# A change to a kernel

A Trainium2 kernel in raw Bass. Each change is traced through the code before it is run; then its result is given, and at the end why.

## The inputs

From the reference program:

~~~python
D_MODEL = 1024
BATCH = 1
SEQ = 256
DEPTH = 2
GRID_W = 64
CTX_LEN = 256
EPS = 1e-6
N_MOD = 6
MLA_HEADS = 8
MLA_Q_RANK = 384
MLA_KV_RANK = 256
MLA_NOPE = 64
MLA_ROPE = 32
MLA_QK = MLA_NOPE + MLA_ROPE
MLA_V = 64
MLA_WIDTH = MLA_HEADS * MLA_V
ROPE_THETA = 10000.0
Q_BLOCK = 128
HY_WIDTH = 256
HY_SHORT = 3
HY_BANDS = 16
HY_EMB = 1 + 2 * HY_BANDS
HY_HIDDEN = 64
HY_DIRS = 2
GM_WIDTH = 256
GM_CHUNK = 128
GM_GROUPS = 4
GM_GROUP_W = GM_WIDTH // GM_GROUPS
N_BRANCH = 3
OFF_Q = 0
OFF_KV = OFF_Q + MLA_Q_RANK
OFF_KR = OFF_KV + MLA_KV_RANK
OFF_HY = OFF_KR + MLA_ROPE
OFF_GM = OFF_HY + 3 * HY_WIDTH
OFF_GT = OFF_GM + 2 * GM_WIDTH
IN_W = OFF_GT + N_BRANCH * D_MODEL
N_EXPERTS = 16
N_GROUPS = 4
EXP_PER_GROUP = N_EXPERTS // N_GROUPS
TOP_K = 2
D_EXPERT = 512
kernel_name = "hybrid_mla_hyena_gmlp_moe_dit"
~~~

The reference program's inputs, by name, type and shape:

~~~text
x: float32 [1, 256, 1024]
c: float32 [1, 1024]
ctx: float32 [1, 256, 1024]
c_ctx: float32 [1024]
w_mod: float32 [2, 1024, 6144]
b_mod: float32 [2, 6144]
norm1_g: float32 [2, 1024]
norm2_g: float32 [2, 1024]
w_in: float32 [2, 1024, 5024]
g_qa: float32 [2, 384]
w_uq: float32 [2, 384, 768]
g_kva: float32 [2, 256]
w_ukv: float32 [2, 256, 1024]
g_qn: float32 [2, 96]
g_kn: float32 [2, 96]
hy_conv_w: float32 [2, 3, 768]
hy_conv_b: float32 [2, 768]
hy_w1: float32 [2, 33, 64]
hy_b1: float32 [2, 64]
hy_w2: float32 [2, 64, 64]
hy_b2: float32 [2, 64]
hy_w3: float32 [2, 64, 512]
hy_b3: float32 [2, 512]
hy_freq: float32 [2, 64]
hy_decay: float32 [2, 2, 256]
hy_bias: float32 [2, 256]
gm_norm_g: float32 [2, 256]
gm_ws: float32 [2, 4, 128, 128]
gm_bs: float32 [2, 4, 128]
w_pa: float32 [2, 512, 1024]
w_pb: float32 [2, 256, 1024]
w_pc: float32 [2, 256, 1024]
w_out: float32 [2, 1024, 1024]
router_w: float32 [1024, 16]
router_b: float32 [16]
moe_w_gate: float32 [2, 16, 1024, 512]
moe_w_up: float32 [2, 16, 1024, 512]
moe_w_down: float32 [2, 16, 512, 1024]
~~~

## The kernel

This version passes the check below. Parts that the changes do not touch are left out, as marked.

~~~python
from contextlib import ExitStack
import numpy as np
import concourse.bass as bass
from concourse import mybir
F32 = mybir.dt.float32
BF16 = mybir.dt.bfloat16
ALU = mybir.AluOpType
ACT = mybir.ActivationFunctionType
AX = mybir.AxisListType
P = 128
D = 1024
KD = D // P
# ... lines 13 to 18 left out
HEADS, NOPE, ROPE, VD = 8, 64, 32, 64
# ... lines 20 to 23 left out
EMB = 1 + 2 * BANDS
HID = 64
GM = 256
GROUPS = 4
OFF_KV = QR
OFF_HY = QR + KVR + ROPE
OFF_GM = OFF_HY + 3 * HY
OFF_GT = OFF_GM + 2 * GM
NE, FE = 16, 512
KF = FE // P
# ... lines 34 to 40 stand in the diff
MORE = 2 * T // SLOTS - 1
TABLES = {}
_at = 0
for _name, _n in (("groups", 4), ("experts", NE), ("iota", SLOTS), ("limit", SPARE), ("row", SPARE),
                  ("expert_of", SPARE), ("count", MORE)):
    TABLES[_name] = (_at, _at + _n)
    _at += _n
NTABLE = _at
ROUND = 12582912.0
TWO_PI_HI = 6.28125
TWO_PI_LO = float(np.float32(2 * np.pi - 6.28125))
COLS = {}
_at = 0
for _name, _n in (("g1", 16), ("g2", 16), ("bmod", 96), ("gqa", 3), ("gkva", 2), ("gqn", 1), ("gkn", 1),
                  ("convw", 18), ("convb", 6), ("hybias", 2), ("gmg", 2), ("b1", 1), ("b2", 1), ("freq", 1)):
    COLS[_name] = (_at, _at + _n)
    _at += _n
NCOLS = _at
FW = 2 * HID + 2 * HY
MIX_UNITS = ["q", "kv", "uq", "ukv", "hy0", "hy1", "hy2", "gm", "p0", "gt00", "gt01", "gt02",
             "p1", "gt10", "gt11", "gt12", "out0", "out1"]
# ... lines 62 to 69 stand in the diff
    ctx = ExitStack()
    with ctx:
        def sb(name, shape, dt=F32):
            return ctx.enter_context(nc.sbuf_tensor(name, shape, dt))
        stage = sb("stage", [P, RING, UNIT])
        whi = sb("whi", [P, RING, UNIT], BF16)
        wlo = sb("wlo", [P, RING, UNIT], BF16)
        xT = sb("xT", [P, KD, T])
        h = sb("h", [P, KD, 2, T], BF16)
        cos_s = sb("cos_s", [P, 2, 256])
        sin_s = sb("sin_s", [P, 2, 256])
        ident = sb("ident", [P, P])
        ones = sb("ones", [P, P])
        rope = sb("rope", [QK, 2, LX])
        rot = sb("rot", [QK, QK])
        rw = sb("rw", [P, KD, NE])
        rb = sb("rb", [P, NE])
        tables = sb("tables", [P, NTABLE])
# ... lines 88 to 93 stand in the diff
        bs = sb("bs", [1, GROUPS * P])
        kfilt = sb("kfilt", [P, DEPTH, 2, 2, HY])
        small = sb("small", [P, 64])
        arena = sb("arena", [P, 52 * 256])
        ps = [ctx.enter_context(nc.psum_tensor(f"bank{i}", [P, 512], F32)) for i in range(8)]
        def kb(a, b):
            return arena[:, a * 256:b * 256]
        def pair(a, n):
            return kb(a, a + 2 * n).bitcast(BF16).rearrange("p (c s t) -> p c s t", c=n, s=2)
        def f32v(a, b, **dims):
# ... lines 104 to 127 left out
        he = kb(16, 20).bitcast(BF16).rearrange("p (k s t) -> p k s t", k=KD, s=2)
# ... lines 129 to 145 left out
        def sem_of(kind):
            if kind not in sems:
                sems[kind] = ctx.enter_context(nc.semaphore(kind))
            return sems[kind]
        def now(kind, *which, by=1):
            counts[kind] = counts.get(kind, 0) + by
            assert (kind, *which) not in found, (kind, which)
            found[(kind, *which)] = counts[kind]
            return sem_of(kind), by
        def after(kind, *which):
            if known is None:
                return sem_of(kind), 1
# ... lines 158 to 164 stand in the diff
            return SEQ.index(("mix", i)) if i < NMIX else NMOD + i
        def mix_unit(l, i):
            return l * NSPLIT + i, dma_unit(l, where(i))
        def expert_unit(l, e, i):
            return l * NSPLIT + NMIX + 2 * e + i, dma_unit(l, NMOD + NMIX + 3 * e + i)
        def col(l, name):
            a, b = COLS[name]
            return cols[:, l, a:b]
        def unit_source(l, name):
# ... lines 174 to 178 left out
            if name == "uq":
                return [(0, 3 * HEADS * QK, ins["w_uq"][l], 3)]
            if name == "ukv":
                return [(0, 2 * HEADS * (NOPE + VD), ins["w_ukv"][l], 2)]
# ... lines 183 to 185 left out
            if name == "gm":
                return [(0, UNIT, w[:, OFF_GM:OFF_GT], 8)]
# ... lines 188 to 191 left out
            if name[:2] == "gt":
                a = OFF_GT + D * int(name[3]) + 512 * int(name[2])
                return [(0, UNIT, w[:, a:a + 512], 8)]
            return [(0, UNIT, ins["w_out"][l][:, 512 * int(name[3]):512 * int(name[3]) + 512], 8)]
        def unit_width(l, name):
            return max(b for _, b, _, _ in unit_source(l, name))
        block = ctx.enter_context(nc.Block())
        def spare_loaded(l):
            return sem_of(f"spare_loaded{l}")
        def spare_pe(l):
            return sem_of(f"spare_tensor{l}")
        def spare_act(l):
            return sem_of(f"spare_scalar{l}")
        def spare_dve(l):
            return sem_of(f"spare_vector{l}")
# ... lines 207 to 209 left out
        X = {k: sem_of("expert_" + k) for k in (
# ... lines 211 to 214 left out
            a, b = TABLES[name]
            return tables[:, a:b]
        @block.sync
        def _(sp):
            for l in range(DEPTH):
                def mod_source(g):
                    return ins["w_mod"][l].rearrange("(k p) (g n) -> g p k n", p=P, n=512)[g]
                for p, (kind, i) in enumerate(SEQ):
                    n = dma_unit(l, p)
# ... lines 224 to 230 stand in the diff
                        sp.dma_start(stage[:, n % RING, :].rearrange("p (k n) -> p k n", k=8),
                                     mod_source(i)).then_inc(s_stage[n % RING], 16)
                        continue
                    name = MIX_UNITS[i]
                    parts = unit_source(l, name)
                    for j, (a, b, src, k) in enumerate(parts):
                        ins_ = sp.dma_start(stage[:, n % RING, a:b].rearrange("p (k n) -> p k n", k=k),
                                            src.rearrange("(k p) n -> p k n", p=P))
                        ins_.then_inc(s_stage[n % RING], 16)
# ... lines 240 to 242 left out
                def fetch_expert(e, i, w, k):
                    if isinstance(e, int) and e == 0:
                        sp.wait_ge(s_lo, su0 + i - RING + 1)
                    elif i == 2:
                        sp.wait_ge(X["down_mm"], reached(l, e, 2, -1))
                    else:
                        sp.wait_ge(s_lo, e * 2 + (su0 + i - 1))
                    src = w[e] if isinstance(e, int) else w[bass.ds(e, 1)].rearrange("a p k n -> (a p) k n")
                    sp.dma_start(stage[:, i, :].rearrange("p (k n) -> p k n", k=k), src).then_inc(s_stage[i], 16)
# ... lines 252 to 256 left out
                with sp.Fori(2, NE) as e:
# ... lines 258 to 261 left out
                sp.wait_ge(s_lo, su0 + 2 * NE)
                sp.wait_ge(X["down_mm"], reached(l, NE - 1, 2, 1))
                sp.wait_ge(*after("spare_listed", l))
                with sp.Fori(0, MORE) as j:
                    row = sp.value_load(spare_list[0:1, bass.ds(j, 1)], min_val=0, max_val=SPARE + NE - 1)
                    e = sp.value_load(spare_list[0:1, bass.ds(j + MORE, 1)], min_val=0, max_val=NE - 1)
                    with sp.If(row > 0):
                        sp.wait_ge(spare_dve(l), j * SPARE_DVE + 1)
                        for i, (w, k) in enumerate(((gate, 8), (up, 8), (down, 4))):
                            sp.dma_start(stage[:, i, :].rearrange("p (k n) -> p k n", k=k),
                                         w[bass.ds(e, 1)].rearrange("a p k n -> (a p) k n")).then_inc(spare_loaded(l), 16)
                sp.wait_ge(*after("moe_added", l))
            for k in range(KD):
                if k % 4 == 0:
                    sp.wait_ge(*after("moe_added", DEPTH - 1))
                    sp.dma_start(out[:, k:k + 4, :], xT[:, k:k + 4, 0:LX]).then_inc(*now("stored", k, by=16))
            sp.wait_ge(*after("stored", 4))
        def landed(l, i):
            n = dma_unit(l, i)
            total = 0
            for m in range(n % RING, n + 1, RING):
                kind, j = SEQ[m % (NMOD + NMIX + NEXP)] if m % (NMOD + NMIX + NEXP) < len(SEQ) else ("expert", 0)
                parts = 3 if kind == "mix" and MIX_UNITS[j][0] == "p" else 1
                total += 16 * parts
            return s_stage[n % RING], total
        @block.gpsimd
        def _(pool):
            for k, (dst, src) in enumerate(((cT[:], ins["cT"]), (cols[:], ins["cols"]),
                                            (ident[:], ins["ident"]), (ones[:], ins["ones"]))):
                pool.dma_start(dst, src).then_inc(*now("small_loaded", k, by=16))
            pool.wait_ge(*after("small_loaded", 3))
# ... lines 293 to 312 left out
        def _(pe):
            def mm(o, a, b, start, stop):
                return nc.tensor.matmul(o, a, b, start=start, stop=stop)
            def mm3(o, w, act, first, last):
                mm(o, w[0], act[0], first, False)
                mm(o, w[0], act[1], False, False)
                return mm(o, w[1], act[0], False, last)
            def weights(slot, k, kn, a, b, base=0):
                w = kn
                return (whi[:, slot, base + k * w + a:base + k * w + b], wlo[:, slot, base + k * w + a:base + k * w + b])
            def project(o, slot, width, a, b, n, hn=None, nk=8, base=0, act=None):
                act = h if act is None else act
                for k in range(nk):
                    last = mm3(o, weights(slot, k, width, a, b, base), (act[:, k, 0, 0:n], act[:, k, 1, 0:n]),
# ... lines 327 to 341 stand in the diff
            pe.wait_ge(*after("filter_loaded", 0, 5))
            for l in range(DEPTH):
                def modulate(g, half):
                    modulation(0, g, 2 * half)
                    modulation(0, g, 2 * half + 1)
                if l > 0:
                    pe.wait_ge(*after("filter_loaded", l, 5))
                mm(ps[0][0:HID, 0:256], fw[0:EMB, 0:HID], zT[0:EMB, 0:256], True, True).then_inc(*now("filt_mm", l, 0))
                modulate(2 * l, 0)
# ... lines 351 to 374 left out
            for l in range(DEPTH):
                n = T if l == 0 else LX
                if l > 0:
                    pe.wait_ge(*after("moe_added", l - 1))
# ... lines 379 to 381 left out
                def norm_sum(which):
                    m = T if which == 0 else n
                    for k in range(KD):
# ... lines 385 to 387 left out
                        mm(ps[1][:, 0:m], ones[:], sq[:, k % 2, 0:m], k == 0, k == KD - 1).then_inc(*now("x_summed", l, which, k))
                norm_sum(0)
                for k in range(KD):
                    pe.wait_ge(*after("h_ready", l, 0, k))
                def unit(i):
                    su, _ = mix_unit(l, i)
                    pe.wait_ge(s_lo, su + 1)
                    return i % RING
# ... lines 396 to 399 left out
                last.then_inc(s_used, 1)
# ... lines 401 to 405 left out
                for k in range(8):
                    last = mm3(o, weights(s, k, KVR + ROPE, KVR, KVR + ROPE), (h[:, k, 0, 0:T], h[:, k, 1, 0:T]), k == 0, k == 7)
                last.then_inc(s_used, 1)
# ... lines 409 to 417 left out
                for tc in range(4):
                    b = 2 + tc
                    for k in range(2):
                        v = [w[:, skv, k * 1024:k * 1024 + 1024].rearrange("p (h c) -> p h c", h=HEADS)[:, :, NOPE:NOPE + VD]
                             for w in (whi, wlo)]
# ... lines 423 to 427 left out
                def heads_project(i):
# ... lines 429 to 434 left out
                    for k in range(3):
                        last = mm3(ps[0][0:QK, 0:n], weights(sq_, k, HEADS * QK, i * QK, i * QK + QK),
                                   (qn[:, k, 0, 0:n], qn[:, k, 1, 0:n]), k == 0, k == 2)
                    last.then_inc(*now("q_mm", l, i))
                    for k in range(2):
                        last = mm3(ps[1][0:NOPE, 0:T], weights(skv, k, 1024, i * P, i * P + NOPE),
# ... lines 441 to 471 left out
                def turn(i, t):
# ... lines 473 to 477 left out
                    elif l == 0:
# ... lines 479 to 494 left out
                for i in range(HEADS + 1):
                    if i < HEADS:
# ... lines 497 to 500 left out
                    if i < HEADS:
                        heads_sum(i)
                    if i < HEADS and i == 0:
# ... lines 504 to 506 left out
                    if i > 0:
                        turn(i - 1, 0)
                        if i < HEADS:
                            if i > 1:
                                pe.wait_ge(*after("a_done", l, (i - 1) * (len(tiles) // 2) - 1))
                            for m in range(MOD_BEFORE):
                                modulation(l, 4 + i, m)
                        turn(i - 1, 1)
                        if i < HEADS:
                            for m in range(MOD_BEFORE, 4):
# ... lines 517 to 521 left out
                    if i < HEADS:
# ... lines 523 to 527 left out
                    if i == HEADS - 1:
                        mm(ps[2][0:1, 0:1], ones[:, 0:1], ones[:, 0:1], True, True).then_inc(s_used, 1)
                        mm(ps[2][0:1, 0:1], ones[:, 0:1], ones[:, 0:1], True, True).then_inc(s_used, 1)
                for c in range(6):
                    if c % 2 == 0:
                        s = unit(4 + c // 2)
                    pe.wait_ge(*(after("pad_copied", l, c - 2) if c >= 2 else after("k_roped", l, HEADS - 1)))
                    last = project(ps[c % 2][:, 0:n], s, 256, (c % 2) * P, (c % 2) * P + P, n)
                    last.then_inc(*now("hy_mm", l, c))
                    if c % 2:
                        mm(ps[2][0:1, 0:1], ones[:, 0:1], ones[:, 0:1], True, True).then_inc(s_used, 1)
                s = unit(7)
                pe.wait_ge(*after("a_done", l, HEADS * (len(tiles) // 2) - 1))
# ... lines 541 to 544 left out
                mm(ps[2][0:1, 0:1], ones[:, 0:1], ones[:, 0:1], True, True).then_inc(s_used, 1)
# ... lines 546 to 605 left out
                for half in range(2):
                    s = unit(8 + 4 * half)
                    if half == 0:
                        pe.wait_ge(*after("a_done", l, HEADS * (len(tiles) // 2) - 1))
# ... lines 610 to 619 left out
                    mm(ps[4][0:1, 0:1], ones[:, 0:1], ones[:, 0:1], True, True).then_inc(s_used, 1)
                    for b in range(3):
# ... lines 622 to 626 left out
                        mm(ps[4][0:1, 0:1], ones[:, 0:1], ones[:, 0:1], True, True).then_inc(s_used, 1)
                for half in range(2):
                    s = unit(16 + half)
                    for j in range(4):
                        c = 4 * half + j
                        pe.wait_ge(*(after("merge_evac", l, chunk - 4) if c < 4 else after("x_mixed", l, c - 4)))
                        for k in range(8):
# ... lines 634 to 636 left out
                            last = mm3(ps[chunk % 4][:, 0:n], weights(s, k, 512, j * P, j * P + P),
# ... lines 638 to 640 left out
                    mm(ps[4][0:1, 0:1], ones[:, 0:1], ones[:, 0:1], True, True).then_inc(s_used, 1)
                norm_sum(1)
                pe.wait_ge(*after("x_mixed", l, 7))
                for k in range(KD):
                    pe.wait_ge(*after("hf_ready", l, k))
                    mm(ps[0][0:NE, 0:n], rw[:, k, :], hf[:, k % 2, 0:n], k == 0, k == KD - 1).then_inc(*now("logits", l, k))
# ... lines 647 to 681 left out
                def expert_in(slot, bank):
                    for m in range(KF):
                        last = project(ps[bank][:, m * P:m * P + P], slot, FE, m * P, m * P + P, P, act=he)
                    return last
                def down_product(half):
                    for k in range(KF):
                        last = mm(ps[4 + half][:, :], hid[:, k * P:k * P + P],
                                  stage[:, 2, k * D + 512 * half:k * D + 512 * half + 512], k == 0, k == KF - 1)
# ... lines 690 to 693 left out
                def gather(e, off):
                    pe.wait_ge(X["tokens_chosen"], reached(l, e, 1, off))
                    for k in range(KD):
# ... lines 697 to 725 left out
                down_base = landed(l, NMOD + NMIX + 2)[1]
# ... lines 727 to 733 left out
                for i in range(2 * NE // 16):
                    mm(ps[0][0:1, 0:1], ones[:, 0:1], ones[:, 0:1], True, True).then_inc(s_used, 16)
                for c in range(KD):
                    scatter(NE - 1, 0, c)
                pe.wait_ge(*after("spare_listed", l))
                with pe.Fori(0, MORE) as j:
                    row = pe.value_load(spare_list[0:1, bass.ds(j, 1)], min_val=0, max_val=SPARE + NE - 1)
                    e = pe.value_load(spare_list[0:1, bass.ds(j + MORE, 1)], min_val=0, max_val=NE - 1)
                    with pe.If(row > 0):
                        pe.wait_ge(spare_dve(l), j * SPARE_DVE + 2)
                        for k in range(KD):
# ... lines 745 to 751 left out
                        pe.wait_ge(spare_dve(l), j * SPARE_DVE + 7)
                        pe.wait_ge(spare_loaded(l), j * 48 + 48)
                        down_product(0)
                        down_product(1).then_inc(spare_pe(l), 1)
                        pe.wait_ge(spare_dve(l), j * SPARE_DVE + 8)
                        for c in range(KD):
                            last = scatter_mm(c, c)
                        last.then_inc(spare_pe(l), 1)
        @block.scalar
# ... lines 761 to 784 stand in the diff
                for c in range(2):
                    act.wait_ge(*after("filt_k", l, c))
                    f(ksq[:, c, :], kf[:, c, :], ACT.Square).then_inc(*now("filt_sq", l, c))
                act.wait_ge(*after("filt_eps", l))
                f(krs[:, :], krs[:, :], ACT.Sqrt).then_inc(*now("filt_root", l))
            for l in range(DEPTH):
                n = T if l == 0 else LX
                def squares(which):
                    m = T if which == 0 else n
                    for k in range(KD):
# ... lines 795 to 798 left out
                        elif which == 0 and k == 0:
                            act.wait_ge(*after("moe_added", l - 1))
                        elif which == 1:
                            act.wait_ge(*after("x_mixed", l, k))
                            if k == 0:
                                act.wait_ge(*after("y_ready", l, 7))
                        if k >= 2:
                            act.wait_ge(*after("x_summed", l, which, k - 2))
                        f(sq[:, k % 2, 0:m], xT[:, k, 0:m], ACT.Square).then_inc(*now("x_squared", l, which, k))
# ... lines 808 to 814 stand in the diff
                    act.wait_ge(*after("q_low", l, 2 if m == 2 else m))
                    if m == 0:
                        act.wait_ge(*after("h_ready", l, 0, 7))
                    if m == 2:
                        act.wait_ge(*after("q_low_sum", l, 0))
                    f(pq[:, m, 0:n], ps[2 + m][:, 0:n], ACT.Copy).then_inc(*now("q_low_copied", l, m))
                    act.wait_ge(*after("q_low_copied", l, m))
                    f(tmp[:, m % 2, 0:n], pq[:, m, 0:n], ACT.Square).then_inc(*now("q_low_sq", l, m))
                split(l, 2)
                for m in range(2):
                    act.wait_ge(*after("kv_low", l, m))
                    act.wait_ge(*after("q_low_sum", l, 1 + m))
                    f(pkv[:, m, :], ps[5 + m][:, :], ACT.Copy).then_inc(*now("kv_low_copied", l, m))
                    act.wait_ge(*after("kv_low_copied", l, m))
                    f(tmp[:, (m + 1) % 2, :], pkv[:, m, :], ACT.Square).then_inc(*now("kv_low_sq", l, m))
                act.wait_ge(*after("kv_low", l, 2))
                f(kr[NOPE:QK, :], ps[7][NOPE:QK, :], ACT.Copy).then_inc(*now("kr_copied", l))
                act.wait_ge(*after("q_low_sum", l, 2))
                f(rq[:, 0, 0:n], ps[0][:, 0:n], ACT.Sqrt, bias=small[:, 60:61], scale=1.0 / QR).then_inc(*now("q_low_root", l))
                act.wait_ge(*after("kv_low_sum", l, 1))
                f(rq[:, 1, :], ps[1][:, :], ACT.Sqrt, bias=small[:, 60:61], scale=1.0 / KVR).then_inc(*now("kv_low_root", l))
                split(l, 3)
# ... lines 837 to 843 stand in the diff
                    act.wait_ge(*after("q_mm", l, i))
                    if i == 0:
                        act.wait_ge(*after("qn_ready", l))
                        act.wait_ge(*after("kvn_ready", l))
                    if i >= 2:
                        act.wait_ge(*after("scores", l, (i - 1) * ntile - 1))
                    f(qh[0:QK, b, 0:n], ps[0][0:QK, 0:n], ACT.Copy).then_inc(*now("q_copied", l, i))
                    act.wait_ge(*after("k_mm", l, i))
                    f(kh[0:NOPE, b, :], ps[1][0:NOPE, :], ACT.Copy).then_inc(*now("k_copied", l, i))
                    act.wait_ge(*after("kr_copied", l))
                    f(kh[NOPE:QK, b, :], kr[NOPE:QK, :], ACT.Copy).then_inc(*now("kr_placed", l, i))
# ... lines 855 to 870 left out
                def exps(i, t):
# ... lines 872 to 876 left out
                    elif seq == 0:
# ... lines 878 to 881 left out
                def turned(i, t):
                    seq = i * ntile + t
                    nk = 4 if t < 2 else 2
                    act.wait_ge(*after("prob_turn", l, seq))
                    if t % 2 == 0:
                        if seq > 0:
                            act.wait_ge(*after("pv", l, seq // 2 - 1))
                    f(pT[:, 0:nk, (t % 2) * P:(t % 2) * P + P],
                      ps[6][:, 0:nk * P].rearrange("p (c q) -> p c q", c=nk), ACT.Copy).then_inc(*now("prob_turned", l, seq))
                for i in range(HEADS + 1):
                    if i < HEADS:
                        head_copies(i)
                    if i > 0:
                        exps(i - 1, 0)
                        exps(i - 1, 1)
                    if i < HEADS:
                        head_roots(i)
                    if i > 0:
                        turned(i - 1, 0)
                        turned(i - 1, 1)
# ... lines 902 to 909 stand in the diff
                    act.wait_ge(*after("hy_mm", l, c))
                    if c >= 2:
                        act.wait_ge(*after("conv_done", l, c - 2))
                    else:
                        act.wait_ge(*after("pads_zero", l))
                    f(pad[:, c % 2, 0:n // 256, 1:257], ps[c % 2][:, 0:n].rearrange("p (s t) -> p s t", t=256),
                      ACT.Copy).then_inc(*now("pad_copied", l, c))
                    if c == 1:
                        split(l, 7)
                    if c == 3:
                        split(l, 8)
                    if c == 5:
                        split(l, 9)
                for st in range(n // 256):
                    act.wait_ge(*after("u_turned", l, st))
                    f(uR, ps[2][:, :].rearrange("p (c t) -> p c t", c=2), ACT.Copy).then_inc(*now("uR_copied", l, st))
# ... lines 926 to 928 left out
                    f(U[:, 0], ps[0][:, :].rearrange("p (f c) -> p f c", f=2), ACT.Copy)
                    f(U[:, 1], ps[1][:, :].rearrange("p (f c) -> p f c", f=2), ACT.Copy).then_inc(*now("U_copied", l, st))
# ... lines 931 to 939 left out
                for tc in range(n // P):
                    act.wait_ge(*after("gv_turned", l, tc))
                    f(vR[:, tc, :], ps[(1, 2)[tc % 2]][:, 0:256], ACT.Copy).then_inc(*now("vR_copied", l, tc))
                chunk = 0
                for half in range(2):
                    for b in range(3):
                        for j in range(4):
# ... lines 947 to 949 left out
                            f(br[:, b, j, 0:n], ps[chunk % 4][:, 0:n], ACT.Copy).then_inc(*now("merge_evac", l, chunk))
                            chunk += 1
                    for b in range(3):
                        split(l, 10 + 4 * half + b)
# ... lines 954 to 960 left out
                    split(l, 13 + 4 * half)
                split(l, 18)
                squares(1)
                split(l, 19)
                for q in range(n // P * 4):
# ... lines 966 to 969 left out
                    f(hR[:, tc, sd, 512 * half:512 * half + 512], ps[4 + q % 4][:, :], ACT.Copy).then_inc(*now("tokens_copied", l, q))
# ... lines 971 to 974 left out
                base = [landed(l, NMOD + NMIX + i)[1] for i in range(2)]
                def split_expert(e, i, off):
                    act.wait_ge(s_stage[i], e * 16 + (base[i] + 16 * off))
                    if isinstance(e, int) and e + off == 0:
                        act.wait_ge(s_used, su0 + i - RING + 1)
# ... lines 980 to 982 left out
                    f(whi[:, i, :], stage[:, i, :], ACT.Copy).then_inc(s_hi, 1)
                def input_hi(half):
                    return f(he[:, 4 * half:4 * half + 4, 0, :], ps[half][:, :].rearrange("p (k t) -> p k t", k=4), ACT.Copy)
# ... lines 986 to 991 left out
                def expert(e, last_one=False):
                    act.wait_ge(X["gate_mm"], reached(l, e, KF, KF - 1))
                    f(sg, ps[2][:, :], ACT.Silu).then_inc(X["gate_silu"], 1)
# ... lines 995 to 997 left out
                    f(selT[:, 0:n], ps[4][:, 0:n], ACT.Copy).then_inc(X["choice_copied"], 1)
# ... lines 999 to 1011 left out
                with act.Fori(0, MORE) as j:
                    row = act.value_load(spare_list[0:1, bass.ds(j, 1)], min_val=0, max_val=SPARE + NE - 1)
                    with act.If(row > 0):
                        for i in range(2):
                            act.wait_ge(spare_loaded(l), j * 48 + 48)
                            f(whi[:, i, :], stage[:, i, :], ACT.Copy).then_inc(spare_act(l), 1)
# ... lines 1018 to 1021 left out
                        f(selT[:, 0:n], ps[4][:, 0:n], ACT.Copy).then_inc(spare_act(l), 1)
                        act.wait_ge(spare_pe(l), j * SPARE_PE + 3)
                        f(sg, ps[2][:, :], ACT.Silu).then_inc(spare_act(l), 1)
# ... lines 1025 to 1028 left out
        def _(dve):
            chain = sem_of("vector_step")
# ... lines 1031 to 1035 left out
            def tt(o, a, b, op):
                return nc.vector.tensor_tensor(o, a, b, op)
# ... lines 1038 to 1040 left out
                return nc.vector.tensor_scalar(o, a, s1, s2, op0, op1)
            def stt(o, a, s, b, op0, op1):
                return nc.vector.scalar_tensor_tensor(out=o, in0=a, scalar=s, in1=b, op0=op0, op1=op1)
            def split(l, i):
                if i < NMIX:
                    su, _ = mix_unit(l, i)
                    width = unit_width(l, MIX_UNITS[i])
                else:
                    su, _ = expert_unit(l, 0, i - NMIX)
                    width = UNIT
# ... lines 1051 to 1058 stand in the diff
                    if i == 0:
                        dve.wait_ge(*after("filter_loaded", l, 5))
                        if l > 0:
                            dve.wait_ge(*after("filt_spec", l - 1, 1))
                    else:
                        dve.wait_ge(*after("filt_sin", l, 0))
                    w = slice(0, HID)
                    bcol = col(l, "b1" if i == 0 else "b2")[w]
                    link(ts(fa[w, :], ps[0][w, 256 * i:256 * i + 256], bcol, col(l, "freq")[w], ALU.add, ALU.mult))
                    link(ts(fk[w, :], fa[w, :], float(1 / (2 * np.pi)), ROUND, ALU.mult, ALU.add))
                    link(ts(fk[w, :], fk[w, :], ROUND, None, ALU.subtract))
# ... lines 1070 to 1075 stand in the diff
                    dve.wait_ge(*after("filt_decay", l, c))
                    tt(kf[:, c, :], ps[2 + c][:, :], decay[:, c, :], ALU.mult).then_inc(*now("filt_k", l, c))
                dve.wait_ge(*after("filt_ssq", l))
                ts(krs[:, :], ps[0][:, 0:256], EPS, None, ALU.add).then_inc(*now("filt_eps", l))
                dve.wait_ge(*after("filt_root", l))
                link(nc.vector.reciprocal(krs[:, :], krs[:, :]))
                for c in range(2):
                    for d in range(2):
                        link(stt(kf[:, c, d * HY:d * HY + HY], kf[:, c, d * HY:d * HY + HY], 1.0 / 256, krs[:, :], ALU.mult, ALU.mult))
                link(ts(kf[0:1, 0, HY:2 * HY], kf[0:1, 0, HY:2 * HY], 0.0, None, ALU.mult))
                for c in range(2):
                    link(tt(kab[:, 0, c, :], kf[:, c, 0:HY], kf[:, c, HY:2 * HY], ALU.add))
                    last = tt(kab[:, 1, c, :], kf[:, c, HY:2 * HY], kf[:, c, 0:HY], ALU.subtract)
# ... lines 1089 to 1094 left out
                                          ).then_inc(*now("filt_copied", l, fch))
            for l in range(DEPTH):
                n = T if l == 0 else LX
                def modulated(part):
                    a, b = (0, 32) if part == 0 else (32, 96)
                    ab = COLS["bmod"][0]
                    dve.wait_ge(s_mod, l * NMOD + (4, NMOD)[part])
                    src = ps[1][:, a:b] if part == 0 else ps[7][:, 256 + a:256 + b]
                    tt(modc[:].rearrange("p a b -> p (a b)")[:, a:b], src, cols[:, l, ab + a:ab + b], ALU.add).then_inc(*now("mod_added", l, part))
                    dve.wait_ge(*after("mod_added", l, part))
# ... lines 1105 to 1110 stand in the diff
                    dve.wait_ge(*after("x_root", l, which))
                    link(nc.vector.reciprocal(rstd[:, 0:m], rstd[:, 0:m]))
                    for k in range(KD):
                        if which == 1 and k >= 2:
                            dve.wait_ge(*after("logits", l, k - 2))
                        link(tt(hf[:, k % 2, 0:m], xT[:, k, 0:m], rstd[:, 0:m], ALU.mult))
                        for st in range(m // 256):
                            c = slice(st * 256, st * 256 + 256)
                            last = ts(hf[:, k % 2, c], hf[:, k % 2, c], gs[:, which, k, st:st + 1],
                                      modc[:, 24 * which + k, st:st + 1], ALU.mult, ALU.add)
# ... lines 1121 to 1128 left out
                        tt(h[:, k, 1, 0:m], hf[:, k % 2, 0:m], h[:, k, 0, 0:m], ALU.subtract).then_inc(*now("h_ready", l, which, k))
                        dve.wait_ge(*after("h_ready", l, which, k))
                normed(0)
                split(l, 0)
                split(l, 1)
                split(l, 2)
                def low_norm(src, r, gname, dst, nk, m, done):
                    link(nc.vector.reciprocal(r, r))
                    for k in range(nk):
                        link(stt(src[:, k, 0:m], src[:, k, 0:m], col(l, gname)[:, k:k + 1], r, ALU.mult, ALU.mult))
                        link(nc.vector.tensor_copy(dst[:, k, 0, 0:m], src[:, k, 0:m]))
                        last = tt(dst[:, k, 1, 0:m], src[:, k, 0:m], dst[:, k, 0, 0:m], ALU.subtract)
                        if k < nk - 1:
                            link(last)
                    last.then_inc(*now(done, l))
                    dve.wait_ge(*after(done, l))
                dve.wait_ge(*after("q_low_root", l))
                dve.wait_ge(*after("q_low_copied", l, 2))
                low_norm(pq, rq[:, 0, 0:n], "gqa", qn, 3, n, "qn_ready")
# ... lines 1148 to 1154 stand in the diff
                    for which, (x, m, root, copied, g) in enumerate((
                            (qh, n, "q_root", "q_copied", "gqn"), (kh, T, "k_root", "kr_placed", "gkn"))):
                        dve.wait_ge(*after(root, l, i))
                        dve.wait_ge(*after(("q_squared", "k_squared")[which], l, i))
                        dve.wait_ge(*after(copied, l, i))
                        link(nc.vector.reciprocal(rq[0:QK, which, 0:m], rq[0:QK, which, 0:m]))
                        stt(x[0:QK, b, 0:m], x[0:QK, b, 0:m], col(l, g)[0:QK], rq[0:QK, which, 0:m],
                            ALU.mult, ALU.mult).then_inc(*now(("q_normed", "k_normed")[which], l, i))
                def head_ropes(i):
                    b = i % 2
# ... lines 1165 to 1188 left out
                def head_out(i, g):
# ... lines 1190 to 1194 left out
                    tt(aT[r, i // 2, 1, c], ps[7][r, 0:256], aT[r, i // 2, 0, c], ALU.subtract).then_inc(*now("a_done", l, seq))
                dve.wait_ge(*after("const_loaded", 9))
                for i in range(HEADS + 1):
# ... lines 1198 to 1202 left out
                    if i < HEADS:
                        head_norms(i)
                    if i > 0 and l == 0:
                        maxes(i - 1, 2)
                        maxes(i - 1, 3)
                    if i < HEADS:
                        pass
                    if i > 0:
                        head_out(i - 1, 0)
                    if i < HEADS:
                        head_ropes(i)
                    if i > 0 and l == 0:
# ... lines 1215 to 1220 stand in the diff
                ns = n // 256
                dve.wait_ge(*after("v_copied", l, 3))
                dve.wait_ge(*after("pv", l, HEADS * (ntile // 2) - 1))
                for b in range(2):
                    for e in (0, 257):
                        last = nc.vector.memset(pad[:, b, :, e:e + 1], 0.0)
                        if (b, e) != (1, 257):
                            link(last)
                last.then_inc(*now("pads_zero", l))
                cw, cbias = col(l, "convw"), col(l, "convb")
                for c in range(6):
# ... lines 1232 to 1238 left out
                    if c == 1:
                        split(l, 7)
                    if c == 3:
                        split(l, 8)
                    if c == 5:
                        split(l, 9)
                tt(z[:, 2:4, 0:n], z[:, 2:4, 0:n], z[:, 4:6, 0:n], ALU.mult).then_inc(*now("u_ready", l))
                for st in range(ns):
# ... lines 1247 to 1256 left out
                    tt(Y[:, 1], Y[:, 1], hyt[:, 1], ALU.subtract).then_inc(*now("Y_ready", l, st))
                    dve.wait_ge(*after("y_back", l, st))
                    dve.wait_ge(*after("u_ready", l))
                    for c in range(2):
# ... lines 1261 to 1264 left out
                        last = tt(bT[:, c, 1, cs], hyb[:, c, :], bT[:, c, 0, cs], ALU.subtract)
# ... lines 1266 to 1276 left out
                for c in range(2):
# ... lines 1278 to 1280 left out
                    tt(mT[:, c, 1, 0:n], gmt[:, c, 0:n], mT[:, c, 0, 0:n], ALU.subtract).then_inc(*now("m_done", l, c))
                chunk = 0
                for half in range(2):
                    y = ylo4 if half == 0 else yhi4
                    chunk += 12
                    for b in range(3):
                        split(l, 10 + 4 * half + b)
                        for j in range(4):
# ... lines 1289 to 1292 left out
                            if b == 2:
# ... lines 1294 to 1297 left out
                                tt(y[:, j, 1, 0:n], br[:, 0, j, 0:n], y[:, j, 0, 0:n], ALU.subtract).then_inc(*now("y_ready", l, 4 * half + j))
                    split(l, 13 + 4 * half)
                split(l, 18)
# ... lines 1301 to 1310 left out
                split(l, 19)
# ... lines 1312 to 1361 left out
                link(tt(rest, byexp, c3[:, :, :, 0], ALU.subtract))
                link(nc.vector.tensor_copy(c3[:, :, :, 1], rest))
                link(tt(rest, rest, c3[:, :, :, 1], ALU.subtract))
# ... lines 1365 to 1395 left out
                def split_expert(e, i, off):
                    dve.wait_ge(s_hi, e * 2 + (su0 + i + 2 * off + 1))
                    tt(wlo[:, i, :], stage[:, i, :], whi[:, i, :], ALU.subtract).then_inc(s_lo, 1)
# ... lines 1399 to 1401 left out
                def input_lo(half):
                    c = slice(4 * half, 4 * half + 4)
                    return tt(he[:, c, 1, :], ps[half][:, :].rearrange("p (k t) -> p k t", k=4), he[:, c, 0, :], ALU.subtract)
                def result_lo(half):
                    c = slice(512 * half, 512 * half + 512)
                    return stt(yR[:, 1, c], ps[4 + half][:, :], csum, yR[:, 0, c], ALU.mult, ALU.subtract)
# ... lines 1408 to 1419 left out
                def adds(e, off):
                    for c in range(KD):
# ... lines 1422 to 1454 left out
                with dve.Fori(0, MORE) as j:
                    row = dve.value_load(spare_list[0:1, bass.ds(j, 1)], min_val=0, max_val=SPARE + NE - 1)
                    with dve.If(row > 0):
                        choose(bass.ds(row * 4, nt)).then_inc(spare_dve(l), 1)
                        for i in range(2):
                            dve.wait_ge(spare_act(l), j * SPARE_ACT + (1 + i))
                            tt(wlo[:, i, :], stage[:, i, :], whi[:, i, :], ALU.subtract).then_inc(spare_dve(l), 1)
# ... lines 1462 to 1473 left out
                        for c in range(KD):
# ... lines 1475 to 1478 left out
                nc.vector.memset(small[:, 62:63], 0.0).then_inc(*now("moe_added", l))
# ... lines 1480 to 1514 left out
def host_layout(a):
# ... lines 1516 to 1548 left out
    return {
        "cT": c(np.stack([chunks(a["c"][0]), chunks(a["c_ctx"])], axis=-1)),
        "cols": cols, "fw": fw, "decay": c(a["hy_decay"].reshape(DEPTH, 2 * HY)),
        "xT": c(a["x"][0].T.reshape(KD, P, LX).transpose(1, 0, 2)),
        "ctxT": c(a["ctx"][0].T.reshape(KD, P, LC).transpose(1, 0, 2)),
        "rw": c(a["router_w"].reshape(KD, P, NE).transpose(1, 0, 2)),
# ... lines 1555 to 1559 left out
def kernel(**inputs):
# ... lines 1561 to 1566 left out
    def program(known):
# ... lines 1568 to 1570 left out
        out = nc.dram_tensor("out_xT", (P, KD, LX), F32, kind="ExternalOutput").ap()
# ... lines 1572 to 1577 left out
~~~

## The check

Each version is built for the chip and then run in the instruction-level simulator with its race detector on. The run must end, and the outputs must be finite and agree with the reference within bounds. A version can fail by a data race, a semaphore race, a deadlock, NaN or inf, wrong values, a read of memory that it has not written, or a refusal by the build. The simulator fills memory that was never written with NaN and refuses most reads of bytes that still belong to an earlier tile. The race detector takes semaphore waits and drains, with what follows from them, as order. Queue order serves between TensorE's matmuls and transposes, except in the row-tile case below; on another engine it does not order a compute instruction's write after an earlier compute instruction's read, whatever the distance. It also counts as data races, when nothing orders them, two engines on one PSUM bank and 32-partition quadrant, reads included; two matmuls from different row tiles of one tiling mode into one bank and quadrant; and two Pool instructions in which different Q7 cores both read or both write the same 16 partitions, the cores being counted from each operand's start partition. A wait on an engine's compute instruction covers its earlier compute instructions. Most reads of SBUF or PSUM bytes last written under another tensor's name are refused, padding included.

## Change 1, to the kernel above

~~~diff
--- before.py
+++ after.py
@@ -34,7 +34,7 @@
 SCALE = float(QK) ** -0.5
 UNIT = 4096
 RING = 3
-MOD_BEFORE = 3
+MOD_BEFORE = 4
 BIG = 1e30
 SLOTS = P
 SPARE = 3 * NE
@@ -62,8 +62,8 @@
 NMOD = 12
 NMIX = len(MIX_UNITS)
 NEXP = 3 * NE
-SEQ = ([("mod", g) for g in range(4)] + [("mix", i) for i in range(5)] + [("mod", g) for g in range(4, NMOD)]
-       + [("mix", i) for i in range(5, NMIX)])
+SEQ = ([("mod", g) for g in range(4)] + [("mix", i) for i in range(4)] + [("mod", g) for g in range(4, NMOD)]
+       + [("mix", i) for i in range(4, NMIX)])
 NSPLIT = NMIX + 2 * NE
 def build(nc, ins, out, known, dump=None):
     counts, found = {}, {}
@@ -88,6 +88,7 @@
         halves = sb("halves", [P, 3, P], BF16)
         cols = sb("cols", [P, DEPTH, NCOLS])
         cT = sb("cT", [P, KD, 2])
+        chl = sb("chl", [P, KD, 2, 2], BF16)
         modc = sb("modc", [P, 48, 2])
         gs = sb("gs", [P, 2, KD, 2])
         ws = sb("ws", [P, GROUPS, P])
@@ -158,7 +159,9 @@
             return sem_of(kind), known[(kind, *which)]
         s_stage = [sem_of(f"stage_loaded{i}") for i in range(RING)]
         s_hi, s_lo, s_used = sem_of("hi_split"), sem_of("lo_split"), sem_of("unit_used")
-        s_mod = sem_of("mod_unit_used")
+        s_mod, s_mod_hi, s_mod_lo = sem_of("mod_unit_used"), sem_of("mod_hi_split"), sem_of("mod_lo_split")
+        def mod_slot(g):
+            return g % RING if g < 4 else 1
         def dma_unit(l, i):
             return l * (NMOD + NMIX + NEXP) + i
         def where(i):
@@ -224,7 +227,7 @@
                     if p >= RING:
                         k0, i0 = SEQ[p - RING]
                         if k0 == "mod":
-                            sp.wait_ge(s_mod, l * NMOD + i0 + 1)
+                            sp.wait_ge(s_mod_lo, l * NMOD + i0 + 1)
                         else:
                             sp.wait_ge(s_lo, mix_unit(l, i0)[0] + 1)
                     if kind == "mod":
@@ -327,15 +330,15 @@
                                k == 0, k == nk - 1)
                 return last
             def modulation(l, g, m):
-                p = SEQ.index(("mod", g))
                 if m == 0:
-                    pe.wait_ge(*landed(l, p))
+                    pe.wait_ge(s_mod_lo, l * NMOD + g + 1)
                     if g == 0 and l == 0:
-                        pe.wait_ge(*after("silu_c"))
+                        pe.wait_ge(*after("c_split"))
                 at = g * 8 + m * 2
                 o = ps[1][:, at:at + 2] if g < 4 else ps[7][:, 256 + at:258 + at]
                 for k in range(KD):
-                    last = mm(o, stage[:, p % RING, k * 512 + m * P:k * 512 + m * P + P], cT[:, k, :], k == 0, k == KD - 1)
+                    last = mm3(o, weights(mod_slot(g), k, 512, m * P, m * P + P), (chl[:, k, 0, :], chl[:, k, 1, :]),
+                               k == 0, k == KD - 1)
                 if m == 3:
                     last.then_inc(s_mod, 1)
             pe.wait_ge(*after("small_loaded", 3))
@@ -761,24 +764,42 @@
         def _(act):
             def f(o, i, func, **kw):
                 return nc.scalar.activation(o, i, func, **kw)
-            def split_hi(i, su, n_landed, width, slot):
+            def split_hi(l, i, su, n_landed, width, slot):
                 act.wait_ge(*n_landed)
+                if i < 3:
+                    act.wait_ge(s_mod, l * NMOD + 4)
+                elif i == 4:
+                    act.wait_ge(s_mod, (l + 1) * NMOD)
                 if su >= RING:
                     act.wait_ge(s_used, su - RING + 1)
                 f(whi[:, slot, 0:width], stage[:, where(i) % RING, 0:width], ACT.Copy).then_inc(s_hi, 1)
             def split(l, i):
                 if i < NMIX:
                     su, _ = mix_unit(l, i)
-                    split_hi(i, su, landed(l, where(i)), unit_width(l, MIX_UNITS[i]), i % RING)
+                    split_hi(l, i, su, landed(l, where(i)), unit_width(l, MIX_UNITS[i]), i % RING)
                 else:
                     su, _ = expert_unit(l, 0, i - NMIX)
-                    split_hi(i, su, landed(l, NMOD + i), UNIT, i % RING)
-            act.wait_ge(*after("small_loaded", 3))
-            f(cT[:], cT[:], ACT.Silu).then_inc(*now("silu_c"))
+                    split_hi(l, i, su, landed(l, NMOD + i), UNIT, i % RING)
+            def mod_hi(l, g):
+                act.wait_ge(*landed(l, SEQ.index(("mod", g))))
+                if g == 4:
+                    act.wait_ge(s_used, mix_unit(l, 1)[0] + 1)
+                elif g > 4 or g == 3:
+                    act.wait_ge(s_mod, l * NMOD + (g if g > 4 else 1))
+                f(whi[:, mod_slot(g), :], stage[:, SEQ.index(("mod", g)) % RING, :], ACT.Copy).then_inc(s_mod_hi, 1)
+            for g in range(3):
+                mod_hi(0, g)
+                if g == 1:
+                    act.wait_ge(*after("small_loaded", 0))
+                    f(cT[:], cT[:], ACT.Silu).then_inc(*now("silu_c"))
+                    act.wait_ge(*after("silu_c"))
+                    f(chl[:, :, 0, :], cT[:], ACT.Copy).then_inc(*now("c_hi"))
             for l in range(DEPTH):
                 for i in range(2):
                     act.wait_ge(*after("filt_arg", l, i))
                     f(fh[0:HID, i, :], fr_[0:HID, :], ACT.Sin).then_inc(*now("filt_sin", l, i))
+                if l == 0:
+                    mod_hi(0, 3)
                 for c in range(2):
                     act.wait_ge(*after("filt_mm", l, 2 + c))
                     f(decay[:, c, :], ps[4 + c][:, :], ACT.Exp).then_inc(*now("filt_decay", l, c))
@@ -808,7 +829,14 @@
                     act.wait_ge(*after("x_summed", l, which, 7))
                     act.wait_ge(*after("eps_set"))
                     f(rstd[:, 0:m], ps[1][:, 0:m], ACT.Sqrt, bias=small[:, 60:61], scale=1.0 / D).then_inc(*now("x_root", l, which))
+                if l > 0:
+                    act.wait_ge(*after("moe_added", l - 1))
+                    mod_hi(l, 0)
+                    mod_hi(l, 1)
                 squares(0)
+                if l > 0:
+                    mod_hi(l, 2)
+                    mod_hi(l, 3)
                 split(l, 0)
                 split(l, 1)
                 for m in range(3):
@@ -837,7 +865,7 @@
                 for tc in range(4):
                     act.wait_ge(*after("v_mm", l, tc))
                     f(V[:, tc, :], ps[2 + tc][:, :], ACT.Copy).then_inc(*now("v_copied", l, tc))
-                split(l, 4)
+                mod_hi(l, 4)
                 ntile = 4 if l == 0 else 2
                 def head_copies(i):
                     b = i % 2
@@ -902,8 +930,13 @@
                         if l == 0:
                             exps(i - 1, 2)
                             exps(i - 1, 3)
-                            turned(i - 1, 2)
-                            turned(i - 1, 3)
+                    if i < HEADS - 1:
+                        mod_hi(l, 5 + i)
+                    elif i == HEADS - 1:
+                        split(l, 4)
+                    if i > 0 and l == 0:
+                        turned(i - 1, 2)
+                        turned(i - 1, 3)
                 split(l, 5)
                 split(l, 6)
                 for c in range(6):
@@ -1051,8 +1084,17 @@
                 slot = i % RING
                 dve.wait_ge(s_hi, su + 1)
                 tt(wlo[:, slot, 0:width], stage[:, where(i) % RING, 0:width], whi[:, slot, 0:width], ALU.subtract).then_inc(s_lo, 1)
+            def mod_lo(l, g):
+                dve.wait_ge(s_mod_hi, l * NMOD + g + 1)
+                slot = mod_slot(g)
+                tt(wlo[:, slot, :], stage[:, SEQ.index(("mod", g)) % RING, :], whi[:, slot, :], ALU.subtract).then_inc(s_mod_lo, 1)
             link(nc.vector.memset(small[:, 60:61], EPS))
             nc.vector.memset(small[:, 61:62], 0.0).then_inc(*now("eps_set"))
+            mod_lo(0, 0)
+            mod_lo(0, 1)
+            dve.wait_ge(*after("c_hi"))
+            tt(chl[:, :, 1, :], cT[:], chl[:, :, 0, :], ALU.subtract).then_inc(*now("c_split"))
+            mod_lo(0, 2)
             for l in range(DEPTH):
                 for i in range(2):
                     dve.wait_ge(*after("filt_mm", l, i))
@@ -1070,6 +1112,8 @@
                     link(stt(fa[w, :], fk[w, :], -TWO_PI_HI, fa[w, :], ALU.mult, ALU.add))
                     link(stt(fa[w, :], fk[w, :], -TWO_PI_LO, fa[w, :], ALU.mult, ALU.add))
                     ts(fr_[w, :], fa[w, :], 3.1415925, -3.1415925, ALU.min, ALU.max).then_inc(*now("filt_arg", l, i))
+                if l == 0:
+                    mod_lo(0, 3)
                 link(nc.vector.memset(fh[HID:HID + 1, 1, :], 1.0))
                 stt(dec[0:1, :], dec[0:1, :], -1.0, dec[0:1, :], ALU.mult, ALU.max).then_inc(*now("decay_abs", l))
                 for c in range(2):
@@ -1105,6 +1149,9 @@
                     at = (8, 32)[part]
                     link(stt(gs[:, part].rearrange("p a b -> p (a b)"), modc[:, at:at + 8, :].rearrange("p a b -> p (a b)"), 1.0,
                              col(l, ("g1", "g2")[part]), ALU.add, ALU.mult))
+                if l > 0:
+                    for g in range(4):
+                        mod_lo(l, g)
                 modulated(0)
                 def normed(which):
                     m = T if which == 0 else n
@@ -1148,7 +1195,7 @@
                 dve.wait_ge(*after("kv_low_root", l))
                 low_norm(pkv, rq[:, 1, :], "gkva", kvn, 2, T, "kvn_ready")
                 split(l, 3)
-                split(l, 4)
+                mod_lo(l, 4)
                 ntile = 4 if l == 0 else 2
                 def head_norms(i):
                     b = i % 2
@@ -1215,6 +1262,10 @@
                         normalised(i - 1, 2)
                         normalised(i - 1, 3)
                         head_out(i - 1, 1)
+                    if i < HEADS - 1:
+                        mod_lo(l, 5 + i)
+                    elif i == HEADS - 1:
+                        split(l, 4)
                 modulated(1)
                 split(l, 5)
                 split(l, 6)
~~~

### Trace

1. The hunks in order.
 - `MOD_BEFORE` goes from 3 to 4, so `modulation(l, 4 + i, m)` runs m = 0..3 between `turn(i-1,0)` and `turn(i-1,1)`.
 - `SEQ` becomes mod 0-3, mix 0-3, mod 4-11, mix 4-17.
 - New SBUF `chl` [128, 8, 2, 2] bf16, 64 bytes per partition.
 - New semaphores `s_mod_hi`, `s_mod_lo`; `mod_slot` gives 0,1,2,0 for g = 0..3, then 1.
 - SP waits `s_mod_lo` in place of `s_mod` before refilling a mod stage slot.
 - PE `modulation` waits `s_mod_lo` and issues `mm3` on `whi`/`wlo`.
 - ACT: `split_hi` gains `s_mod` waits; `mod_hi` and its calls; the `small_loaded` wait moves; `turned(2)`, `turned(3)` move.
 - DVE: `mod_lo`, `c_split` and calls.

2. Stage slots. Positions p: mod 0-3 at 0..3, mix 0-3 at 4..7, mod 4..11 at 8..15, mix 4 at 16, mix 17 at 29. NMOD+NMIX = 30, NEXP = 48, total 78, divisible by 3, so `n % RING` equals `p % RING` in both layers. mix 0-3 sit at stage 1,2,0,1; `where(i) % RING` gives the same. mix 4 at 16 has slot 1, and 16 = NMOD + 4, so later units are unchanged. Stage refills wait for the lo split of p-3, and that subtraction itself waited for `s_hi` or `s_mod_hi`. Both stage readers are therefore finished.

3. Does `landed` count correctly? It walks `SEQ` for every m, and "p" parts are 3 only for mix. Recomputed from the new `SEQ`, it remains consistent.

4. `whi`/`wlo` slot writers. Mix i uses `i % RING`, mod g uses `mod_slot`. Order in layer 0: mod 0,1,2 in slots 0,1,2; mod 3 in slot 0 after `s_mod >= 1`, that is, after PE finished g 0. Then mix 0,1,2 wait `s_mod >= 4`; mix 3 in slot 0 waits `s_used >= su - 2` = 1, mix 0's release. PE's order of releases determines whether that is mix 0, and it consumes units in order.

5. mod 4 into slot 1: `s_used >= mix_unit(l,1)[0]+1` = 2, so mix 1 ("kv") is used. PE's kv project has two `s_used` increments visible: `last.then_inc(s_used, 1)` in the q section (before line 401) and after `KVR + ROPE`. Those are mix 0 and mix 1, so the count of 2 is right. mix 2 and 3 (slots 2, 0) are held through the head loop and released at `i == HEADS - 1` by two dummy matmuls.

6. mod 5+i for i = 0..6 go to slot 1 with `s_mod >= l*12 + g`; for g = 5 that is 5, meaning mods 0..4 were consumed. PE consumes mod 4+i in head iteration i>0 under `if i < HEADS`, so i = 1..7 consumes mods 5..11. mod 4 is consumed at `i == 0`, lines 504 to 506, left out; the block is `if i < HEADS and i == 0`, consistent with four modulations there.

7. Do the head iterations deadlock? ACT at iteration i issues `mod_hi(5+i)` after `exps(i-1,3)` and before `turned(i-1,2)`. It waits for `s_mod >= 5+i`: mod 4+i consumed. PE at iteration i runs `turn(i-1,0)`, the four modulations of mod 4+i, then `turn(i-1,1)`.
 - Trip i = 0: ACT waits `s_mod >= 5`, mod 4 by PE at i = 0, which needs `s_mod_lo` 5, which DVE posts at `mod_lo(l,4)` before the head loop. Satisfied.
 - Trip i = 3: mod 7 was split by ACT and DVE at the end of trip 2. PE waits `a_done` for i-1 = 2, index 2*2-1 = 3, which is head 1's second `head_out`, done by DVE in trip 2 before `mod_lo(7)`. PE then multiplies. Nothing in PE's modulation depends on `turned(2,2)`. PE's `turn` body is left out, but `turn(i-1,0)` concerns tile 0, whose `exps` ACT has issued.
 - DVE at trip 3: `head_out(2,1)` needs pv, which needs `turned(2,2)`, which ACT reaches after `mod_hi(8)` needing PE's mod 7. DVE's `mod_lo(7)` was issued in trip 2. No cycle.
 - Trip 7: `split(l,4)` on ACT waits `s_mod >= 12`, with mod 11 consumed by PE at trip 7 before `turn(6,1)`. mod 11 was split in trip 6 (5+6). This closes.

8. Does the DVE order strand mix 4's lo split? `split(l,4)` in trip 7 waits `s_hi` 5. ACT posts hi of mix 4 after `s_used >= 4-3+1` = 2, plus in layer 1 18+32=50 offset: su = 54, wait 52, mix 1 of layer 1. Fine; slot 1 then holds mod 11, freed by `s_mod`. Mix 5 (slot 2) needs `s_used >= 3`, from trip 7 of PE.

9. SP stage feed. mod 7 at p = 11 needs p = 8 (mod 4) lo-split; mix 4 at p = 16 needs p = 13, mod 9 lo. mix 5 at 17 needs mod 10. No dependence runs backwards.

10. Layer 0 startup. ACT runs `mod_hi` 0, 1, the silu after `small_loaded` 0, then `c_hi`, then `mod_hi` 2. `cT` is the first DMA; is `after("small_loaded", 0)` = 16 a sound wait when four DMAs share that semaphore? The old wait was `small_loaded` 3 = 64, the full total. The Pool loop issues `cT`, `cols`, `ident`, `ones` back to back with only the final wait on 64. The Trainium skill's DMA page states that DMAs in flight sharing one semaphore can fill the count: each engine posts its +1 independently, so 16 can be reached by increments of `cols`, `ident` or `ones` before `cT` has landed. No printed line between the issues orders them.

11. Does anything else order `cT` before the silu? `act.wait_ge(*landed(l, ...))` concerns SP stage DMAs, `s_mod_hi` nothing from Pool. ACT has no earlier wait on 64; that wait was removed with `act.wait_ge(*after("small_loaded", 3))`. So the ACT read of `cT` rests on a value that increments of four unordered DMAs can meet. That is a semaphore race on any schedule, because the detector looks at which increments can satisfy the wait. Data order to `cT` fails with it, but the semaphore is the origin.

12. Remaining places. `c_split` on DVE reads `cT` and writes `chl` lo; PE waits it at g 0. `f(cT)` waits `silu_c` before `c_hi`. ACT's later steps sit behind PE and DVE chains. In layer 1 `mod_hi(1,0)` follows `moe_added`; stage and `whi` users of the experts precede that, and PE's `s_mod` for g = 3 waits 13. PE consumes layer-1 mods 0-3 in left-out lines or in the l-loop of `modulate(2 * l, 0)`; those lines, 351 to 405, are partly omitted.

13. `mod_hi(0,3)` waits `s_mod >= 1`: PE's `modulate(0,0)` and further halves follow `filt_mm` 0 and finish mod 0 before mod 3; the ACT sits after `filt_sin` 1, which needs `filt_mm` 1. The lines between are left out, but the wait is satisfied by mod 0 alone, which was split at startup.

14. Forecast: the slot rotation and the head-loop handshake close on printed lines, whereas `act.wait_ge(*after("small_loaded", 0))` waits for 16 on a semaphore that four concurrent DMAs raise by 16 each. It is met at the very start, before any other candidate, and holds on every schedule. A semaphore race is expected.

Verdict before the run: it fails with a semaphore race (chance of passing: 8 in 100).

### Result

The version failed with a semaphore race.

~~~text
SemaphoreRace: Activation (I-10271) waits for semaphore $132 small_loaded >= 16, which can be met by Pool (I-389) (incremented it to 16) and also by Pool (I-392) (incremented it to 64): on hardware the wait may pass after either.
~~~

## Trying a fix

Steps 10 and 11 found it: Activation's wait for small_loaded >= 16 can be met by Pool's increment to 16 or to 64. Waiting for entry 3 cures it. Separately, layer 1's squares(0) precedes mod_hi 2 and 3, which PE likely needs before norm_sum(0); they move ahead.

~~~diff
--- before.py
+++ after.py
@@ -791,5 +791,5 @@
                 mod_hi(0, g)
                 if g == 1:
-                    act.wait_ge(*after("small_loaded", 0))
+                    act.wait_ge(*after("small_loaded", 3))
                     f(cT[:], cT[:], ACT.Silu).then_inc(*now("silu_c"))
                     act.wait_ge(*after("silu_c"))
@@ -834,8 +834,7 @@
                     mod_hi(l, 0)
                     mod_hi(l, 1)
-                squares(0)
-                if l > 0:
                     mod_hi(l, 2)
                     mod_hi(l, 3)
+                squares(0)
                 split(l, 0)
                 split(l, 1)
~~~

The count 64 needs all four Pool loads, so no partial sum meets it. In layer 1 `squares(0)` waits at k = 2 for `x_summed`, while PE likely waits for mod 2 and 3 before `norm_sum(0)`; the new order breaks that cycle, and `mod_hi(1, 3)` needs only mod 0 consumed. Slot reuse and head handshakes close on printed lines. Left-out PE waits and the accuracy of the three bf16 products remain risks, so a pass is likely, not certain. Chance of passing: 77 in 100.

The patched version passed the check.

The pass confirms both hunks together, not on a chip. The wait for 64 cures the race; `Silu` gives up starting before `cols`, `ident` and `ones` land. The move gives up splitting mods 2 and 3 behind `squares(0)`. It rests on left-out PE lines and was not tested alone, so the deadlock stays unproven. "close on printed lines" says too much: PE's `turn` and the `i == 0` modulations are left out.

## Why change 1 failed

The Trainium skill's DMA page gives the deciding rule: each engine posts its own +1, so DMAs in flight that share a semaphore can fill each other's count, and only the full total shows that all have landed. Before the change, `act.wait_ge(*after("small_loaded", 3))` stood ahead of the `Silu`.

A chip could be harmed: `f(cT[:], cT[:], ACT.Silu)` could start on bytes that have not landed, and feed wrong values to every modulation. Not run.

The trace in hindsight. Steps 10 and 11 decided it, and their values hold.

Step 12 is false in "or in the l-loop of `modulate(2 * l, 0)`": `modulate` calls `modulation(0, g, ...)`, so that loop consumes layer-0 mods only.

That step also left open whether layer 1's `squares(0)` could stand ahead of `mod_hi(l, 2)`. A deadlock there is likely, but the failing run stopped at the race and the patched version changed both places, so no run settles it.

Steps 5, 6, 7, 12 and 13 rested partly on left-out lines, so step 14 says too much with "close on printed lines".

To carry over. When a change lowers a wait on a semaphore that several DMAs in flight share, check whether increments from the other DMAs could also reach the lower value; only the full total shows that all have landed.
